# A change to a kernel

A Trainium2 kernel in Tile for eight cores. Each change is traced through the code before it is run; then its result is given, and at the end why.

## The inputs

From the reference program:

~~~python
D_MODEL = 1024
BATCH = 1
SEQ = 512
DEPTH = 1
DEC_BATCH = 1
DEC_SEQ = 1024
PAST_LEN = 128
N_FOURIER_GROUPS = 4
FOURIER_GROUP_DIM = 128
FOURIER_WIDTH = N_FOURIER_GROUPS * FOURIER_GROUP_DIM
N_RET_HEADS = 8
RET_QK_DIM = 64
RET_V_DIM = 128
RET_QK_WIDTH = N_RET_HEADS * RET_QK_DIM
RET_V_WIDTH = N_RET_HEADS * RET_V_DIM
CHUNK = 128
ROPE_THETA = 10000.0
D_FF = 2816
CONV_WIDTH = 3
NORM_EPS = 1e-6
GN_EPS = 1e-5
IN_SPLITS = [FOURIER_WIDTH, RET_QK_WIDTH, RET_QK_WIDTH, RET_V_WIDTH, RET_V_WIDTH, D_MODEL, D_MODEL]
IN_WIDTH = sum(IN_SPLITS)
kernel_name = "hybrid_fnet_retention_convglu_encoder"
_drawn_inputs = setup_float32
def setup_float32(seed: int = 0) -> dict:
    key = jax.random.key(0)
    ks = jax.random.split(key, 16)
    f32 = jnp.float32
    gamma0 = 1.0 - 2.0 ** (-5.0 - np.arange(N_RET_HEADS, dtype=np.float32))
    logit0 = jnp.asarray(np.log(gamma0 / (1.0 - gamma0)).astype(np.float32))
    decay_logit = logit0[None, None, :] + 0.05 * jax.random.normal(ks[7], (DEPTH, 2, N_RET_HEADS), f32)
    return {
        "x_prompt": jax.random.normal(ks[0], (BATCH, SEQ, D_MODEL), f32),
        "x_sample": jax.random.normal(ks[1], (DEC_BATCH, DEC_SEQ, D_MODEL), f32),
        "norm1_g": 1.0 + 0.02 * jax.random.normal(ks[2], (DEPTH, D_MODEL), f32),
        "w_in": jax.random.normal(ks[3], (DEPTH, D_MODEL, IN_WIDTH), f32) * D_MODEL ** -0.5,
        "w_four_proj": jax.random.normal(ks[4], (DEPTH, FOURIER_WIDTH, D_MODEL), f32) * FOURIER_WIDTH ** -0.5,
        "w_ret_proj": jax.random.normal(ks[5], (DEPTH, RET_V_WIDTH, D_MODEL), f32) * RET_V_WIDTH ** -0.5,
        "w_out": jax.random.normal(ks[6], (DEPTH, D_MODEL, D_MODEL), f32) * D_MODEL ** -0.5,
        "ret_decay_logit": decay_logit,
        "norm2_g": 1.0 + 0.02 * jax.random.normal(ks[8], (DEPTH, D_MODEL), f32),
        "w_up": jax.random.normal(ks[9], (DEPTH, D_MODEL, 2 * D_FF), f32) * D_MODEL ** -0.5,
        "conv_w": jax.random.normal(ks[10], (DEPTH, CONV_WIDTH, D_FF), f32) * CONV_WIDTH ** -0.5,
        "conv_b": 0.01 * jax.random.normal(ks[11], (DEPTH, D_FF), f32),
        "w_down": jax.random.normal(ks[12], (DEPTH, D_FF, D_MODEL), f32) * D_FF ** -0.5,
        "final_norm_g": 1.0 + 0.02 * jax.random.normal(ks[13], (D_MODEL,), f32),
    }
def setup_float32(seed=0):
    import zlib
    import numpy as np
    out = dict(_drawn_inputs(seed))
    spreads = {}
    factors = {'norm1_g': 3.409, 'norm2_g': 4.077, 'conv_b': 23.395, 'final_norm_g': 7.509}
    for name, (base, spread) in spreads.items():
        noise = np.random.default_rng([zlib.crc32(name.encode()), seed]).standard_normal(out[name].shape)
        drawn = base * np.exp(spread * noise) if base else spread * noise
        out[name] = __import__('jax').numpy.asarray(drawn.astype(out[name].dtype))
    for name, factor in factors.items():
        out[name] = (out[name] * factor).astype(out[name].dtype)
    return out
def setup_inputs():
    return {k: jnp.asarray(v).astype(jnp.bfloat16) for k, v in setup_float32(0).items()}
~~~

## The kernel

This version passes the check below. Parts that the changes do not touch are left out, as marked.

~~~python
import math
import ml_dtypes
import numpy as np
import concourse.bass as bass
import concourse.tile as tile
from concourse import mybir
from concourse.libnrt import (
    PhysicalAddress,
    get_dma_mask_from_physical,
    logical_to_physical_core_id,
)
BF = mybir.dt.bfloat16
F32 = mybir.dt.float32
I32 = mybir.dt.int32
AF = mybir.ActivationFunctionType
OP = mybir.AluOpType
AX = mybir.AxisListType
NCOL = 1542
# ... lines 19 to 22 left out
def _tables():
# ... lines 24 to 28 left out
    rope = np.concatenate([cq, cq, c, c, -sq, sq, -s, s], axis=1)
    t["rope"] = rope.reshape(8, 128, 256).transpose(1, 0, 2).astype(ml_dtypes.bfloat16)
    def seq(n):
        a = 2 * np.pi * ((np.arange(n)[:, None] * np.arange(n)[None, :]) % n) / n
        k = n // 128
        tab = np.stack([np.cos(a), -np.sin(a)], 0).reshape(2, k, 128, n)
        return tab.transpose(2, 0, 1, 3).astype(ml_dtypes.bfloat16)
    t["fs"] = seq(512)
    t["fp"] = seq(256)
    p1 = 2 * np.pi * np.arange(512) / 1024
    p2 = 2 * np.pi * np.arange(256) / 512
    tw = np.concatenate(
        [np.cos(p1).reshape(4, 128), np.cos(p2).reshape(2, 128), np.sin(p1).reshape(4, 128), np.sin(p2).reshape(2, 128)], 0
    )
    t["tw"] = tw.T.astype(np.float32)
    a = 2 * np.pi * ((np.arange(128)[:, None] * np.arange(128)[None, :]) % 128) / 128
    cc, ss = np.cos(a) / math.sqrt(128), np.sin(a) / math.sqrt(128)
    t["ch"] = np.concatenate(
        [cc[:, :64], ss[:, :64], cc[:, 64:], ss[:, 64:]], 1
    ).astype(ml_dtypes.bfloat16)
# ... lines 49 to 56 stand in the diff
    taken = 0
    out = {}
    order = sorted(range(8), key=lambda r: bin(get_dma_mask_from_physical(src_phys, dst_phys[r])).count("1"))
    for r in order:
        free = get_dma_mask_from_physical(src_phys, dst_phys[r]) & ~taken
        es = [e for e in range(16) if free >> e & 1][:2]
        assert len(es) == 2
        m = sum(1 << e for e in es)
# ... lines 65 to 67 left out
def kernel(tc: tile.TileContext, ins: dict, outs: list) -> None:
    nc = tc.nc
    tabs = {k: nc.inline_tensor(v, name="tab_" + k) for k, v in _tables().items()}
    x_p, x_s = ins["x_prompt"], ins["x_sample"]
    w_in = ins["w_in"]
    pid = nc.partition_id()
# ... lines 74 to 76 left out
    ):
        A1, A2, BB, CC = 0, 49408, 49408 + 90112, 49408 + 90112 + 49152
        cnt = [0]
        def at(off, shape, dt, name):
            return big.tile(shape, dt, name=name, offset=off)
        class Bump:
            def __init__(self, off, end):
                self.off, self.end = off, end
            def __call__(self, shape, dt, name):
                n = int(np.prod(shape[1:])) * mybir.dt.size(dt)
                n = (n + 31) // 32 * 32
                t = at(self.off, shape, dt, name)
                self.off += n
                assert self.off <= self.end, (name, self.off, self.end)
                return t
        def mm(shape=(128, 512)):
            cnt[0] += 1
            return ps.tile(list(shape), F32, name=f"mm{cnt[0]}", tag="mm", bufs=5)
        def tr():
            cnt[0] += 1
            return ps.tile([128, 8, 128], BF, name=f"tr{cnt[0]}", tag="tr", bufs=3)
        c = Bump(CC, CC + 24128)
        ident = c([128, 128], BF, "ident")
        ones = c([128, 128], BF, "ones")
        vecs = c([128, 128], F32, "vecs")
        xo = c([128, 8, 196], BF, "xo")
        uo = c([128, 8, 196], BF, "uo")
        sgr = c([128, 8, 196], BF, "sgr")
        ta = c([128, 8, 196], BF, "ta")
# ... lines 106 to 113 stand in the diff
        o_raw = a.off
        wf = a([128, 8, 128], BF, "wf")
        wqk = a([128, 8, 128], BF, "wqk")
        wv = a([128, 8, 128], BF, "wv")
        qq = at(o_raw, [128, 12, 128], BF, "qq")
        zk = at(o_raw + 3072, [128, 12, 128], BF, "zk")
# ... lines 120 to 148 stand in the diff
        rbuf = a([128, NCOL], BF, "rbuf")
        wg = [at(BB + 8192 * i, [128, 8, 512], BF, f"wg{i}") for i in range(6)]
        wfour = at(A1 + 24672, [128, 4, 1024], BF, "wfour")
        wret = at(A1 + 24672 + 8192, [128, 8, 1024], BF, "wret")
        wout = at(A1, [128, 8, 1024], BF, "wout")
        sc = nc.scalar
        sy = nc.sync
# ... lines 156 to 197 stand in the diff
            y0 = ti.bitcast(F32)
            src = y0
            for _ in range(2):
                ve.tensor_tensor(out=t, in0=src, in1=src, op=OP.mult)
# ... lines 202 to 262 stand in the diff
            for k in range(8):
                pe.transpose(p[:, k, :], xt[t][:, 128 * k : 128 * (k + 1)], ident[:])
            sc.activation(out=sqs[:], in_=xt[t][:], func=AF.Square, accum_out=ssq[:, t : t + 1])
            ve.tensor_copy(out=xT[:, :, coff[t] : coff[t] + 128], in_=p[:])
        def rst(lo, hi):
# ... lines 268 to 274 stand in the diff
                pe.matmul(
                    p[:, 0:384], lhsT=xT[:, k, coff[t] : coff[t] + 128], rhs=wall[:, k, :], start=k == 0, stop=k == 7
                )
            sc.activation(out=proj[:, t, :], in_=p[:, 0:384], func=AF.Copy, scale=rstd[:, t : t + 1])
        rcnt = [0]
        def ropes(t0, c0):
            a_, b_ = rtmp[2 * (rcnt[0] % 2)], rtmp[2 * (rcnt[0] % 2) + 1]
            rcnt[0] += 1
            src = proj[:, t0 : t0 + 4, 128:256]
            ve.tensor_tensor(out=a_[:], in0=src, in1=rope[:, c0 : c0 + 4, 0:128], op=OP.mult)
            s5 = proj[:, t0 : t0 + 4, 128:256].rearrange("p t (a h d) -> p t a h d", a=2, h=2)
            r5 = rope[:, c0 : c0 + 4, 128:256].rearrange("p t (a h d) -> p t a h d", a=2, h=2)
            b5 = b_[:].rearrange("p t (a h d) -> p t a h d", a=2, h=2)
# ... lines 288 to 299 stand in the diff
            p = tr()
            for i in range(4):
# ... lines 302 to 316 stand in the diff
            )
        def ret_states(t0, n):
            kvs = []
            for g in range(n // 4):
                p = mm()
                for i in range(4):
                    t = t0 + 4 * g + i
                    pe.matmul(p[:, 128 * i : 128 * (i + 1)], lhsT=kfb[:, t, :], rhs=proj[:, t, 256:384], start=True, stop=True)
                kvs.append(p)
            def kv(i, lo):
                return kvs[i // 4][lo : lo + 64, 128 * (i % 4) : 128 * (i % 4 + 1)]
            for i in range(n - 1):
                ve.scalar_tensor_tensor(
                    out=S[0:64, t0 + i + 1, :], in0=S[0:64, t0 + i, :], scalar=g128[0:64], in1=kv(i, 0), op0=OP.mult, op1=OP.add
                )
                b = n - 1 - i
                ve.scalar_tensor_tensor(
                    out=S[64:128, t0 + b - 1, :], in0=S[64:128, t0 + b, :], scalar=g128[64:128], in1=kv(b, 64),
                    op0=OP.mult, op1=OP.add,
                )
            sc.activation(out=Sb[:, t0 : t0 + n, :], in_=S[:, t0 : t0 + n, :], func=AF.Copy)
        ocnt = [0]
        def ret_out(t0):
            u = ocnt[0] % 2
            ocnt[0] += 1
            o = mm()
            for i in range(4):
                t = t0 + i
                sl = o[:, 128 * i : 128 * (i + 1)]
                pe.matmul(sl, lhsT=sT[:, t, :], rhs=proj[:, t, 256:384], start=True, stop=False)
# ... lines 347 to 363 stand in the diff
            f0 = proj[:, t0 : t0 + h, 0:128]
            f1 = proj[:, t0 + h : t0 + n, 0:128]
            lc, ls = lhsC[:, l0 : l0 + h, :], lhsS[:, l0 : l0 + h, :]
            ve.tensor_tensor(out=lc[:, :, 0:64], in0=f0[:, :, 0:64], in1=f1[:, :, 0:64], op=OP.add)
            ve.tensor_tensor(out=ls[:, :, 0:64], in0=f0[:, :, 64:128], in1=f1[:, :, 64:128], op=OP.add)
            o, m1, m2 = (ftm[:, i, 0:h, :] for i in range(3))
            gp.tensor_tensor(out=o, in0=f0, in1=f1, op=OP.subtract)
            ve.tensor_tensor(out=m1, in0=o, in1=tw[:, l0 : l0 + h].unsqueeze(2).to_broadcast([128, h, 128]), op=OP.mult)
            ve.tensor_tensor(out=m2, in0=o, in1=tw[:, 6 + l0 : 6 + l0 + h].unsqueeze(2).to_broadcast([128, h, 128]), op=OP.mult)
            ve.tensor_tensor(out=lc[:, :, 64:128], in0=m1[:, :, 0:64], in1=m2[:, :, 64:128], op=OP.subtract)
            ve.tensor_tensor(out=ls[:, :, 64:128], in0=m2[:, :, 0:64], in1=m1[:, :, 64:128], op=OP.add)
            p = mm()
            N = 64 * n
            for k in range(h):
                pe.matmul(p[:, 0:N], lhsT=lc[:, k, :], rhs=tab[:, 0, k, :], start=k == 0, stop=False)
                pe.matmul(p[:, 0:N], lhsT=ls[:, k, :], rhs=tab[:, 1, k, :], start=False, stop=k == h - 1)
            yv = ybuf[:, s0 : s0 + 2 * N].rearrange("p (m two) -> p m two", two=2)
# ... lines 381 to 412 stand in the diff
            for arm in tc.SwitchCoreId([mybir.EngineType.Pool], n=256):
                h = arm.logical % 8
                base = arm.logical - h
                phys = [logical_to_physical_core_id(base + r, node_id_4=arm.node_id_4, trn_type="TRN2") for r in range(8)]
                masks = _a2a_masks(arm.pa.phys, phys)
                trs = []
                for r in range(8):
                    pa = PhysicalAddress.from_phys(phys[r])
                    def dst(ap):
                        return bass.Dst(ap, rid=pa.rid, pnc=pa.pnc, write_sem=cc.sems[0].sem)
                    hp = 64 * (h % 2)
                    ps0, ss0 = PB - 1 + 64 * r, SB - 1 + 128 * r
                    trs.append(
                        bass.RemoteDMATransfer(
                            dma_engine_mask=masks[r],
                            pieces=[
                                ([ybuf[:, ps0 : ps0 + 66]], [dst(yrecv[hp : hp + 64, h // 2, 0:66])]),
                                ([ybuf[:, ss0 : ss0 + 130]], [dst(yrecv[hp : hp + 64, h // 2, 66:196])]),
                                ([rbuf[:, ps0 : ps0 + 66]], [dst(rrecv[:, h, 0:66])]),
                                ([rbuf[:, ss0 : ss0 + 130]], [dst(rrecv[:, h, 66:196])]),
                            ],
                            alu_op=bass.HOSTGEN_ALU_COPY,
                        )
# ... lines 436 to 459 stand in the diff
                mt = m + e
                for k in range(8):
                    pe.matmul(
                        p[:, 196 * e : 196 * (e + 1)], lhsT=wg[mt // 4][:, k, 128 * (mt % 4) : 128 * (mt % 4 + 1)],
                        rhs=uo[:, k, :], start=k == 0, stop=k == 7,
                    )
            dst_t = (sgr, ta, tb)[m // 8]
            j = m % 8
            p3 = p[:, 0:392].rearrange("p (e n) -> p e n", e=2)
            sc.activation(out=dst_t[:, j : j + 2, :], in_=p3, func=AF.Tanh, scale=0.5)
            if m < 8:
# ... lines 471 to 481 stand in the diff
                pe.matmul(p[:, 0:196], lhsT=wfour[:, k, 128 * m : 128 * (m + 1)], rhs=yrecv[:, k, :], start=k == 0, stop=k == 3)
            for k in range(8):
# ... lines 484 to 503 stand in the diff
            g = at(A2 + 8192 * i, [128, 8, 256], BF, f"wug{i}")
            v = at(A2 + 8192 * i + 4096, [128, 8, 256], BF, f"wuv{i}")
            sy.dma_start(out=g[:], in_=wu_k[:, :, 256 * i : 256 * (i + 1)])
            sy.dma_start(out=v[:], in_=wu_k[:, :, 2816 + 256 * i : 2816 + 256 * (i + 1)])
            wu.append((g, v))
        wd = []
        wd_k = ins["w_down"][0].rearrange("(k p) n -> p k n", p=128)
        for i in range(11):
            d = at(A1 + 4096 * i, [128, 2, 1024], BF, f"wd{i}")
# ... lines 513 to 532 stand in the diff
            for k in range(8):
# ... lines 534 to 599 stand in the diff
~~~

## The check

Each version is built for the chip and then run in the instruction-level simulator with its race detector on. The run must end, and the outputs must be finite and agree with the reference within bounds. A version can fail by a data race, a semaphore race, a deadlock, NaN or inf, wrong values, a read of memory that it has not written, or a refusal by the build. The simulator fills memory that was never written with NaN and refuses most reads of bytes that still belong to an earlier tile. Tile gives a tile its slot at its first write; tiles of one tag take their slots in the order in which the code first writes them, while other ready work may be reordered; a deadlock over slots is found when the kernel is built.

## Change 1, to the kernel above

~~~diff
--- before.py
+++ after.py
@@ -49,8 +49,9 @@
     j = np.arange(128)[:, None].astype(np.float64)
     i = np.arange(128)[None, :].astype(np.float64)
     eq = np.where(j < 64, i + 1, 128 - i)
-    pos = np.concatenate([eq, np.maximum(i - j, 0), np.maximum(j - i, 0), 127 - j, j], 1)
+    pos = np.concatenate([eq, np.maximum(i - j, 0), np.maximum(j - i, 0), 127 - j, j, t.pop("tw")], 1)
     t["pos"] = pos.astype(np.float32)
+    t["pair"] = (np.equal.outer(np.arange(128) % 64, np.arange(128) % 64) / 1024).astype(np.float32)
     t["id"] = np.eye(128).astype(ml_dtypes.bfloat16)
     return t
 def _a2a_masks(src_phys, dst_phys):
@@ -106,8 +107,10 @@
         tb = c([128, 8, 196], BF, "tb")
         yrecv = c([128, 4, 196], BF, "yrecv")
         rrecv = c([128, 8, 196], BF, "rrecv")
-        fing = c([128, 1024], BF, "fing")
-        small = c([128, 64], F32, "small")
+        fing = c([128, 512], BF, "fing")
+        small = c([128, 128], F32, "small")
+        pair = c([128, 128], F32, "pair")
+        lgb = c([128, 2], BF, "lgb")
         xT = at(A1, [128, 8, NCOL], BF, "xT")
         xt = [at(A1 + 24672 + 2048 * i, [128, 1024], BF, f"xt{i}") for i in range(12)]
         a = Bump(A2, A2 + 90112)
@@ -120,29 +123,32 @@
         o_t = a.off
         wfT = a([128, 8, 128], BF, "wfT")
         vrows = a([128, 128], BF, "vrows")
+        vrows1 = a([128, 128], BF, "vrows1")
         chn = a([128, 128], BF, "chn")
         kfb = a([128, 12, 128], BF, "kfb")
         wall = a([128, 8, 384], BF, "wall")
         fsT = a([128, 2, 4, 512], BF, "fsT")
         fpT = a([128, 2, 2, 256], BF, "fpT")
-        tw = a([128, 12], F32, "tw")
         lhsC = a([128, 6, 128], BF, "lhsC")
         lhsS = a([128, 6, 128], BF, "lhsS")
         ftm = a([128, 3, 4, 128], BF, "ftm")
         rope = a([128, 8, 256], BF, "rope")
         rtmp = [a([128, 4, 128], BF, f"rtmp{i}") for i in range(4)]
-        pos = a([128, 386], F32, "pos")
+        pos = a([128, 398], F32, "pos")
+        tw = pos[:, 386:398]
+        own_r = a([128, 3, 196], F32, "own_r")
+        own_i = a([128, 196], F32, "own_i")
+        dtm = a([128, 128], F32, "dtm")
         qdec = a([128, 128], BF, "qdec")
         dmat = a([128, 128], BF, "dmat")
         proj = a([128, 12, 384], BF, "proj")
-        qqT = a([128, 12, 128], BF, "qqT")
-        zkT = a([128, 12, 128], BF, "zkT")
+        qkT = a([128, 3, 8, 128], BF, "qkT")
         qfbT = a([128, 12, 128], BF, "qfbT")
         sT = a([128, 12, 128], BF, "sT")
         S = a([128, 12, 128], F32, "S")
         Sb = a([128, 12, 128], BF, "Sb")
         o_osq = a.off
-        osq = [a([128, 4, 128], F32, f"osq{i}") for i in range(2)]
+        osq = [a([128, 4, 128], BF, f"osq{i}") for i in range(2)]
         sqs = at(o_osq, [128, 1024], BF, "sqs")
         rtok = [a([128, 4, 128], BF, f"rtok{i}") for i in range(2)]
         ybuf = a([64, NCOL], BF, "ybuf")
@@ -156,42 +162,45 @@
         ve = nc.vector
         gp = nc.gpsimd
         pe = nc.tensor
-        sy.dma_start(out=ident[:], in_=tabs["id"][:, :])
-        for i in range(8):
-            sy.dma_start(out=xt[i][:], in_=x_s[0, 128 * i : 128 * (i + 1), :])
-        for i in range(4):
-            sy.dma_start(out=xt[8 + i][:], in_=x_p[0, 128 * i : 128 * (i + 1), :])
-        ve.memset(vrows[:], 0.0)
-        sc.dma_start(out=vrows[0:8, :], in_=ins["norm1_g"][0].rearrange("(k p) -> k p", p=128))
-        sc.dma_start(out=vrows[8:16, :], in_=ins["norm2_g"][0].rearrange("(k p) -> k p", p=128))
-        sc.dma_start(out=vrows[16:82, :], in_=ins["conv_w"][0].flatten().rearrange("(k p) -> k p", p=128))
-        sc.dma_start(out=vrows[82:104, :], in_=ins["conv_b"][0].rearrange("(k p) -> k p", p=128))
-        w_k = w_in[0].rearrange("(k p) n -> p k n", p=128)
-        sc.dma_start(out=wf[:], in_=w_k[:, :, bass.ds((pid // 2) * 128, 128)])
-        sc.dma_start(out=wqk[:, :, 0:64], in_=w_k[:, :, bass.ds(pid * 64 + 512, 64)])
-        sc.dma_start(out=wqk[:, :, 64:128], in_=w_k[:, :, bass.ds(pid * 64 + 1024, 64)])
-        sc.dma_start(out=wv[:], in_=w_k[:, :, bass.ds(pid * 128 + 1536, 128)])
-        sc.dma_start(out=chn[:], in_=tabs["ch"][:, bass.ds((pid % 2) * 128, 128)])
-        lgx = small[:, 0:2]
-        lgb = at(CC + 24064, [128, 2], BF, "lgb")
-        sc.dma_start(out=lgb[:], in_=ins["ret_decay_logit"][0].rearrange("a b -> b a").to_broadcast([128, 2]))
-        sc.dma_start(out=pos[:], in_=tabs["pos"][:, :])
-        sc.dma_start(out=rope[:], in_=tabs["rope"][:, :, :])
-        sc.dma_start(out=tw[:], in_=tabs["tw"][:, :])
-        sc.dma_start(out=fsT[:], in_=tabs["fs"][:, :, :, :])
-        sc.dma_start(out=fpT[:], in_=tabs["fp"][:, :, :, :])
-        sc.dma_start(out=fing[:], in_=ins["final_norm_g"].rearrange("(o n) -> o n", o=1).to_broadcast([128, 1024]))
-        ve.memset(ones[:], 1.0)
-        gp.memset(zk[:], 0.0)
         gp.memset(S[:], 0.0)
         for lo, hi in ((0, 2), (514, 516), (1540, 1542)):
             gp.memset(xT[:, :, lo:hi], 0.0)
             gp.memset(ybuf[:, lo:hi], 0.0)
             gp.memset(rbuf[:, lo:hi], 0.0)
-        for i in range(6):
+        w_k = w_in[0].rearrange("(k p) n -> p k n", p=128)
+        ve.memset(vrows1[:], 0.0)
+        ve.memset(ones[:], 1.0)
+        ve.memset(vrows[:], 0.0)
+        sc.dma_start(out=vrows1[0:8, :], in_=ins["norm1_g"][0].rearrange("(k p) -> k p", p=128))
+        sc.dma_start(out=lgb[:], in_=ins["ret_decay_logit"][0].rearrange("a b -> b a").to_broadcast([128, 2]))
+        sc.dma_start(out=wf[:], in_=w_k[:, :, bass.ds((pid // 2) * 128, 128)])
+        sc.dma_start(out=wqk[:, :, 0:64], in_=w_k[:, :, bass.ds(pid * 64 + 512, 64)])
+        sc.dma_start(out=wqk[:, :, 64:128], in_=w_k[:, :, bass.ds(pid * 64 + 1024, 64)])
+        sc.dma_start(out=wv[:], in_=w_k[:, :, bass.ds(pid * 128 + 1536, 128)])
+        sy.dma_start(out=ident[:], in_=tabs["id"][:, :])
+        for i in range(3):
+            sy.dma_start(out=xt[i][:], in_=x_s[0, 128 * i : 128 * (i + 1), :])
+        sy.dma_start(out=chn[:], in_=tabs["ch"][:, bass.ds((pid % 2) * 128, 128)])
+        for i in range(3, 5):
+            sy.dma_start(out=xt[i][:], in_=x_s[0, 128 * i : 128 * (i + 1), :])
+        sy.dma_start(out=pos[:], in_=tabs["pos"][:, :])
+        for i in range(5, 8):
+            sy.dma_start(out=xt[i][:], in_=x_s[0, 128 * i : 128 * (i + 1), :])
+        sy.dma_start(out=rope[:], in_=tabs["rope"][:, :, :])
+        for i in range(4):
+            sy.dma_start(out=xt[8 + i][:], in_=x_p[0, 128 * i : 128 * (i + 1), :])
+        sy.dma_start(out=wg[0][:], in_=w_k[:, :, 2560:3072])
+        sy.dma_start(out=fsT[:], in_=tabs["fs"][:, :, :, :])
+        sy.dma_start(out=wg[1][:], in_=w_k[:, :, 3072:3584])
+        sy.dma_start(out=fpT[:], in_=tabs["fp"][:, :, :, :])
+        sy.dma_start(out=vrows[8:16, :], in_=ins["norm2_g"][0].rearrange("(k p) -> k p", p=128))
+        sy.dma_start(out=vrows[16:82, :], in_=ins["conv_w"][0].flatten().rearrange("(k p) -> k p", p=128))
+        sy.dma_start(out=vrows[82:104, :], in_=ins["conv_b"][0].rearrange("(k p) -> k p", p=128))
+        for i in range(2, 6):
             sy.dma_start(out=wg[i][:], in_=w_k[:, :, 2560 + 512 * i : 2560 + 512 * (i + 1)])
         sy.dma_start(out=wfour[:], in_=ins["w_four_proj"][0].rearrange("(k p) n -> p k n", p=128))
         sy.dma_start(out=wret[:], in_=ins["w_ret_proj"][0].rearrange("(k p) n -> p k n", p=128))
+        sy.dma_start(out=wout[:], in_=ins["w_out"][0].rearrange("(k p) n -> p k n", p=128))
         ncount = [0]
         def newton(y, v, t, ti):
             ve.tensor_scalar(out=ti, in0=v.bitcast(I32), scalar1=-0.5, scalar2=float(0x5F3759DF), op0=OP.mult, op1=OP.add)
@@ -202,61 +211,71 @@
                 ve.scalar_tensor_tensor(out=t, in0=t, scalar=-0.5, in1=v, op0=OP.mult, op1=OP.mult)
                 ve.scalar_tensor_tensor(out=y, in0=t, scalar=1.5, in1=src, op0=OP.add, op1=OP.mult)
                 src = y
-        vp = tr()
-        pe.transpose(vp[:, 0, :], vrows[:], ident[:])
-        ve.tensor_copy(out=vecs[:], in_=vp[:, 0, :])
-        g1 = vecs[:, 0:8]
+        g1 = vecs[:, 104:112]
         g2 = vecs[:, 8:16]
+        lgx = small[:, 0:2]
+        lab = small[:, 2:4]
+        lg = small[:, 4:6]
+        lgq = small[:, 6:7]
+        kd = small[:, 7:9]
+        g128 = small[:, 9:10]
         ve.tensor_copy(out=lgx, in_=lgb[:])
-        lab = small[:, 2:4]
         ve.tensor_scalar(out=lab, in0=lgx, scalar1=-1.0, scalar2=None, op0=OP.mult)
         ve.tensor_tensor(out=lab, in0=lab, in1=lgx, op=OP.min)
         sc.activation(out=lab, in_=lab, func=AF.Exp)
         sc.activation(out=lab, in_=lab, func=AF.Ln, bias=1.0)
-        lg = small[:, 4:6]
         ve.scalar_tensor_tensor(out=lg, in0=lgx, scalar=0.0, in1=lab, op0=OP.min, op1=OP.subtract)
-        lgq = small[:, 6:7]
         ve.tensor_copy(out=lgq[0:64], in_=lg[0:64, 0:1])
         ve.tensor_copy(out=lgq[64:128], in_=lg[64:128, 1:2])
-        dtm = at(o_osq + 2048, [128, 128], F32, "dtm")
-        sc.activation(out=qdec[:], in_=pos[:, 0:128], func=AF.Exp, scale=lgq)
-        ve.tensor_scalar(out=dtm[:], in0=pos[:, 128:256], scalar1=lg[:, 0:1], scalar2=None, op0=OP.mult)
-        ve.scalar_tensor_tensor(out=dtm[:], in0=pos[:, 256:384], scalar=lg[:, 1:2], in1=dtm[:], op0=OP.mult, op1=OP.add)
-        sc.activation(out=dmat[:], in_=dtm[:], func=AF.Exp)
-        kd = small[:, 7:9]
-        sc.activation(out=kd[:, 0:1], in_=pos[:, 384:385], func=AF.Exp, scale=lg[:, 0:1])
-        sc.activation(out=kd[:, 1:2], in_=pos[:, 385:386], func=AF.Exp, scale=lg[:, 1:2])
-        g128 = small[:, 9:10]
         sc.activation(out=g128, in_=lgq, func=AF.Exp, scale=128.0)
-        wp = tr()
-        for k in range(8):
-            pe.transpose(wp[:, k, :], wf[:, k, :], ident[:])
-        ve.tensor_copy(out=wfT[:], in_=wp[:])
-        for half in range(2):
-            wm = mm()
-            for k in range(4):
-                pe.matmul(wm[:, 128 * k : 128 * (k + 1)], lhsT=wfT[:, 4 * half + k, :], rhs=chn[:], start=True, stop=True)
-            ve.tensor_tensor(
-                out=wall[:, 4 * half : 4 * half + 4, 0:128],
-                in0=wm[:].rearrange("p (k n) -> p k n", k=4),
-                in1=g1[:, 4 * half : 4 * half + 4].unsqueeze(2).to_broadcast([128, 4, 128]),
-                op=OP.mult,
+        def decay():
+            sc.activation(out=qdec[:], in_=pos[:, 0:128], func=AF.Exp, scale=lgq)
+            ve.tensor_scalar(out=dtm[:], in0=pos[:, 128:256], scalar1=lg[:, 0:1], scalar2=None, op0=OP.mult)
+            ve.scalar_tensor_tensor(
+                out=dtm[:], in0=pos[:, 256:384], scalar=lg[:, 1:2], in1=dtm[:], op0=OP.mult, op1=OP.add
             )
-        ve.tensor_tensor(
-            out=wall[:, :, 128:256], in0=wqk[:], in1=g1.unsqueeze(2).to_broadcast([128, 8, 128]), op=OP.mult
-        )
+            sc.activation(out=dmat[:], in_=dtm[:], func=AF.Exp)
+            sc.activation(out=kd[:, 0:1], in_=pos[:, 384:385], func=AF.Exp, scale=lg[:, 0:1])
+            sc.activation(out=kd[:, 1:2], in_=pos[:, 385:386], func=AF.Exp, scale=lg[:, 1:2])
         vmean = small[:, 16:24]
-        ve.tensor_reduce(out=vmean, in_=wv[:], axis=AX.X, op=OP.add)
-        ve.tensor_scalar(out=vmean, in0=vmean, scalar1=1.0 / 128, scalar2=None, op0=OP.mult)
-        for k in range(8):
-            ve.tensor_scalar(
-                out=wall[:, k, 256:384], in0=wv[:, k, :], scalar1=vmean[:, k : k + 1], scalar2=g1[:, k : k + 1],
-                op0=OP.subtract, op1=OP.mult,
-            )
+        def wall_prep():
+            vp = tr()
+            pe.transpose(vp[:, 0, :], vrows1[:], ident[:])
+            ve.tensor_copy(out=g1, in_=vp[:, 0, 0:8])
+            wp = tr()
+            for k in range(8):
+                pe.transpose(wp[:, k, :], wf[:, k, :], ident[:])
+            ve.tensor_copy(out=wfT[:], in_=wp[:])
+            for half in range(2):
+                wm = mm()
+                for k in range(4):
+                    pe.matmul(
+                        wm[:, 128 * k : 128 * (k + 1)], lhsT=wfT[:, 4 * half + k, :], rhs=chn[:], start=True, stop=True
+                    )
+                ve.tensor_tensor(
+                    out=wall[:, 4 * half : 4 * half + 4, 0:128],
+                    in0=wm[:].rearrange("p (k n) -> p k n", k=4),
+                    in1=g1[:, 4 * half : 4 * half + 4].unsqueeze(2).to_broadcast([128, 4, 128]),
+                    op=OP.mult,
+                )
+            for k in range(8):
+                ve.tensor_scalar(
+                    out=wall[:, k, 128:256], in0=wqk[:, k, :], scalar1=g1[:, k : k + 1], scalar2=None, op0=OP.mult
+                )
+            ve.tensor_reduce(out=vmean, in_=wv[:], axis=AX.X, op=OP.add)
+            ve.tensor_scalar(out=vmean, in0=vmean, scalar1=1.0 / 128, scalar2=None, op0=OP.mult)
+            for k in range(8):
+                ve.tensor_scalar(
+                    out=wall[:, k, 256:384], in0=wv[:, k, :], scalar1=vmean[:, k : k + 1], scalar2=g1[:, k : k + 1],
+                    op0=OP.subtract, op1=OP.mult,
+                )
+        def vecs_prep():
+            vp = tr()
+            pe.transpose(vp[:, 0, :], vrows[:], ident[:])
+            ve.tensor_copy(out=vecs[:, 0:104], in_=vp[:, 0, 0:104])
         ssq = small[:, 24:36]
         rstd = small[:, 36:48]
-        nt = small[:, 48:52]
-        nti = small[:, 52:56]
+        scr = iter(range(56, 128, 4))
         coff = [SB + 128 * i for i in range(8)] + [PB + 128 * i for i in range(4)]
         def xpose(t):
             p = tr()
@@ -268,7 +287,8 @@
             ve.tensor_scalar(
                 out=ssq[:, lo:hi], in0=ssq[:, lo:hi], scalar1=1.0 / 1024, scalar2=1e-6, op0=OP.mult, op1=OP.add
             )
-            newton(rstd[:, lo:hi], ssq[:, lo:hi], nt[:, 0 : hi - lo], nti[:, 0 : hi - lo].bitcast(I32))
+            q0, q1 = next(scr), next(scr)
+            newton(rstd[:, lo:hi], ssq[:, lo:hi], small[:, q0 : q0 + 4], small[:, q1 : q1 + 4].bitcast(I32))
         def project(t):
             p = mm()
             for k in range(8):
@@ -288,12 +308,12 @@
             for h in range(2):
                 ve.tensor_tensor(out=b5[:, :, :, h, :], in0=s5[:, :, :, 1 - h, :], in1=r5[:, :, :, h, :], op=OP.mult)
             ve.tensor_tensor(out=qq[:, t0 : t0 + 4, 0:64], in0=a_[:, :, 0:64], in1=b_[:, :, 0:64], op=OP.add)
-            ve.tensor_copy(out=qq[:, t0 : t0 + 4, 64:128], in_=qq[:, t0 : t0 + 4, 0:64])
+            ve.tensor_tensor(out=qq[:, t0 : t0 + 4, 64:128], in0=a_[:, :, 0:64], in1=b_[:, :, 0:64], op=OP.add)
             ve.tensor_tensor(out=zk[:, t0 : t0 + 4, 64:128], in0=a_[:, :, 64:128], in1=b_[:, :, 64:128], op=OP.add)
-            ve.tensor_scalar(
+            gp.tensor_scalar(
                 out=kfb[:, t0 : t0 + 4, 0:64], in0=zk[:, t0 : t0 + 4, 64:128], scalar1=kd[:, 0:1], scalar2=None, op0=OP.mult
             )
-            ve.tensor_scalar(
+            gp.tensor_scalar(
                 out=kfb[:, t0 : t0 + 4, 64:128], in0=zk[:, t0 : t0 + 4, 64:128], scalar1=kd[:, 1:2], scalar2=None, op0=OP.mult
             )
         def ret_scores(t0):
@@ -302,15 +322,15 @@
                 pe.transpose(p[:, i, :], qq[:, t0 + i, :], ident[:])
             for i in range(4):
                 pe.transpose(p[:, 4 + i, :], zk[:, t0 + i, :], ident[:])
-            sc.activation(out=qqT[:, t0 : t0 + 4, :], in_=p[:, 0:4, :], func=AF.Copy)
-            sc.activation(out=zkT[:, t0 : t0 + 4, :], in_=p[:, 4:8, :], func=AF.Copy)
+            g = t0 // 4
+            sc.activation(out=qkT[:, g, :, :], in_=p[:], func=AF.Copy)
             ve.tensor_tensor(
-                out=qfbT[:, t0 : t0 + 4, :], in0=qqT[:, t0 : t0 + 4, :],
+                out=qfbT[:, t0 : t0 + 4, :], in0=qkT[:, g, 0:4, :],
                 in1=qdec[:].unsqueeze(1).to_broadcast([128, 4, 128]), op=OP.mult,
             )
             s = mm()
             for i in range(4):
-                pe.matmul(s[:, 128 * i : 128 * (i + 1)], lhsT=zkT[:, t0 + i, :], rhs=qqT[:, t0 + i, :], start=True, stop=True)
+                pe.matmul(s[:, 128 * i : 128 * (i + 1)], lhsT=qkT[:, g, 4 + i, :], rhs=qkT[:, g, i, :], start=True, stop=True)
             ve.tensor_tensor(
                 out=sT[:, t0 : t0 + 4, :], in0=s[:].rearrange("p (t n) -> p t n", t=4),
                 in1=dmat[:].unsqueeze(1).to_broadcast([128, 4, 128]), op=OP.mult,
@@ -347,17 +367,17 @@
                 pe.matmul(sl, lhsT=qfbT[:, t, :], rhs=Sb[:, t, :], start=False, stop=True)
             o3 = o[:].rearrange("p (t n) -> p t n", t=4)
             sc.activation(out=osq[u][:], in_=o3, func=AF.Square)
-            v = small[:, 56:60]
+            qs = [next(scr) for _ in range(4)]
+            v, r, n0, n1 = (small[:, q : q + 4] for q in qs)
             ve.tensor_reduce(out=v, in_=osq[u][:], axis=AX.X, op=OP.add)
             ve.tensor_scalar(out=v, in0=v, scalar1=1.0 / 128, scalar2=1e-5, op0=OP.mult, op1=OP.add)
-            r = small[:, 60:64]
-            newton(r, v, nt[:], nti[:].bitcast(I32))
+            newton(r, v, n0, n1.bitcast(I32))
             ve.tensor_tensor(out=rtok[u][:], in0=o3, in1=r.unsqueeze(2).to_broadcast([128, 4, 128]), op=OP.mult)
             p = tr()
             for i in range(4):
                 pe.transpose(p[:, i, :], rtok[u][:, i, :], ident[:])
             sc.activation(
-                out=rbuf[:, coff[t0] : coff[t0] + 512], in_=p[:, 0:4, :].rearrange("p t n -> p (t n)"), func=AF.Copy
+                out=rbuf[:, coff[t0] : coff[t0] + 512], in_=p[:, 0:4, :].rearrange("p t n -> p (t n)"), func=AF.Copy, scale=0.5
             )
         def fourier(t0, n, tab, l0, s0):
             h = n // 2
@@ -381,32 +401,53 @@
             scale = 1.0 / math.sqrt(2 * N)
             sc.activation(out=yv[:, :, 0], in_=p[0:64, 0:N], func=AF.Copy, scale=scale)
             ve.tensor_scalar(out=yv[:, :, 1], in0=p[64:128, 0:N], scalar1=scale, scalar2=None, op0=OP.mult)
-        for t in range(4):
+        xosq = tb
+        def rsq_cols(v_ps):
+            v, t, y = own_r[:, 0, :], own_r[:, 1, :], own_r[:, 2, :]
+            ve.tensor_scalar(out=v, in0=v_ps, scalar1=1.0 / 1024, scalar2=1e-6, op0=OP.mult, op1=OP.add)
+            newton(y, v, t, own_i[:].bitcast(I32))
+            return y
+        def own_uo():
+            gp.tensor_tensor(out=xosq[:], in0=xo[:], in1=xo[:], op=OP.mult)
+            vo = mm()
+            for k in range(8):
+                pe.matmul(vo[:, 0:196], lhsT=ones[:], rhs=xosq[:, k, :], start=k == 0, stop=k == 7)
+            ro = rsq_cols(vo[:, 0:196])
+            gp.tensor_tensor(out=uo[:], in0=xo[:], in1=g1.unsqueeze(2).to_broadcast([128, 8, 196]), op=OP.mult)
+            gp.tensor_tensor(out=uo[:], in0=uo[:], in1=ro.unsqueeze(1).to_broadcast([128, 8, 196]), op=OP.mult)
+        for t in range(2):
+            xpose(t)
+        wall_prep()
+        for t in range(2, 4):
             xpose(t)
         rst(0, 4)
+        gp.memset(zk[:, :, 0:64], 0.0)
         for t in range(4, 8):
             xpose(t)
             project(t - 4)
         rst(4, 8)
+        decay()
         ropes(0, 0)
-        ret_scores(0)
         for t in range(8, 12):
             xpose(t)
             project(t - 4)
         rst(8, 12)
         ve.tensor_copy(out=xo[:, :, 0:66], in_=xT[:, :, bass.ds(pid * 64 + PB - 1, 66)])
         ve.tensor_copy(out=xo[:, :, 66:196], in_=xT[:, :, bass.ds(pid * 128 + SB - 1, 130)])
+        ret_scores(0)
         ropes(4, 4)
-        ret_states(0, 8)
-        ret_scores(4)
         for t in range(8, 12):
             project(t)
+        ret_scores(4)
+        ret_states(0, 8)
+        ropes(8, 0)
         fourier(0, 8, fsT, 0, SB)
+        ret_scores(8)
+        ret_states(8, 4)
+        vecs_prep()
+        own_uo()
         ret_out(0)
         ret_out(4)
-        ropes(8, 0)
-        ret_states(8, 4)
-        ret_scores(8)
         fourier(8, 4, fpT, 4, PB)
         ret_out(8)
         with tc.collective(replica_groups=[list(range(8))], shared_outs=[yrecv[:], rrecv[:]], sems=1) as cc:
@@ -436,24 +477,6 @@
                     )
                 cc.remote_dma_fused(trs)
             cc.wait_inc(cc.sems[0], 16, acquire=[yrecv[:], rrecv[:]])
-        xsq = at(BB, [128, 8, 196], BF, "xsq")
-        own_r = at(o_osq, [128, 3, 196], F32, "own_r")
-        def rsq_cols(v_ps):
-            v, t, y = own_r[:, 0, :], own_r[:, 1, :], own_r[:, 2, :]
-            ve.tensor_scalar(out=v, in0=v_ps, scalar1=1.0 / 1024, scalar2=1e-6, op0=OP.mult, op1=OP.add)
-            ti = own_i[:].bitcast(I32)
-            newton(y, v, t, ti)
-            return y
-        own_i = at(o_osq + 2368, [128, 196], F32, "own_i")
-        o_own2 = A2 + 90112
-        xosq = at(o_t, [128, 8, 196], BF, "xosq")
-        gp.tensor_tensor(out=xosq[:], in0=xo[:], in1=xo[:], op=OP.mult)
-        vo = mm()
-        for k in range(8):
-            pe.matmul(vo[:, 0:196], lhsT=ones[:], rhs=xosq[:, k, :], start=k == 0, stop=k == 7)
-        ro = rsq_cols(vo[:, 0:196])
-        for k in range(8):
-            ve.scalar_tensor_tensor(out=uo[:, k, :], in0=xo[:, k, :], scalar=g1[:, k : k + 1], in1=ro, op0=OP.mult, op1=OP.mult)
         for m in range(0, 24, 2):
             p = mm()
             for e in range(2):
@@ -471,11 +494,13 @@
                 ve.scalar_tensor_tensor(
                     out=sgr[:, j : j + 2, :], in0=sgr[:, j : j + 2, :], scalar=1.0, in1=p3, op0=OP.add, op1=OP.mult
                 )
-        sy.dma_start(out=wout[:], in_=ins["w_out"][0].rearrange("(k p) n -> p k n", p=128))
-        for k in range(8):
-            ve.scalar_tensor_tensor(
-                out=rrecv[:, k, :], in0=rrecv[:, k, :], scalar=0.5, in1=sgr[:, k, :], op0=OP.mult, op1=OP.mult
-            )
+        b = Bump(BB, BB + 49152)
+        hT = b([128, 22, 194], BF, "hT")
+        recv = [b([128, 8, 512], BF, f"recv{i}") for i in range(3)]
+        for i in range(3):
+            gp.memset(recv[i][:], 0.0)
+        for k in range(0, 8, 4):
+            ve.tensor_tensor(out=rrecv[:, k : k + 4, :], in0=rrecv[:, k : k + 4, :], in1=sgr[:, k : k + 4, :], op=OP.mult)
         for m in range(8):
             p = mm()
             for k in range(4):
@@ -484,20 +509,15 @@
                 pe.matmul(p[:, 196:392], lhsT=wret[:, k, 128 * m : 128 * (m + 1)], rhs=rrecv[:, k, :], start=k == 0, stop=k == 7)
             ve.scalar_tensor_tensor(out=ta[:, m, :], in0=ta[:, m, :], scalar=1.0, in1=p[:, 0:196], op0=OP.add, op1=OP.mult)
             ve.scalar_tensor_tensor(out=tb[:, m, :], in0=tb[:, m, :], scalar=1.0, in1=p[:, 196:392], op0=OP.add, op1=OP.mult)
-            gp.tensor_tensor(out=ta[:, m, :], in0=ta[:, m, :], in1=tb[:, m, :], op=OP.add)
+            ve.tensor_tensor(out=ta[:, m, :], in0=ta[:, m, :], in1=tb[:, m, :], op=OP.add)
         x2 = xo
-        vn = mm()
         for m in range(8):
             p = mm()
             for k in range(8):
                 pe.matmul(p[:, 0:196], lhsT=wout[:, k, 128 * m : 128 * (m + 1)], rhs=ta[:, k, :], start=k == 0, stop=k == 7)
             ve.scalar_tensor_tensor(out=x2[:, m, :], in0=p[:, 0:196], scalar=0.5, in1=xo[:, m, :], op0=OP.mult, op1=OP.add)
-            gp.tensor_tensor(out=tb[:, m, :], in0=x2[:, m, :], in1=x2[:, m, :], op=OP.mult)
-        for m in range(8):
-            pe.matmul(vn[:, 0:196], lhsT=ones[:], rhs=tb[:, m, :], start=m == 0, stop=m == 7)
-        r2 = rsq_cols(vn[:, 0:196])
-        for k in range(8):
-            ve.scalar_tensor_tensor(out=uo[:, k, :], in0=x2[:, k, :], scalar=g2[:, k : k + 1], in1=r2, op0=OP.mult, op1=OP.mult)
+            sc.activation(out=uo[:, m, :], in_=x2[:, m, :], func=AF.Copy, scale=g2[:, m : m + 1])
+            sc.activation(out=tb[:, m, :], in_=x2[:, m, :], func=AF.Square)
         wu = []
         wu_k = ins["w_up"][0].rearrange("(k p) n -> p k n", p=128)
         for i in range(11):
@@ -513,20 +533,21 @@
             wd.append(d)
         for i in (6, 7, 8, 9, 10, 0, 1, 2, 3, 4, 5):
             sy.dma_start(out=wd[i][:], in_=wd_k[:, 2 * i : 2 * i + 2, :])
-        b = Bump(BB + 3200, BB + 49152)
-        hT = b([128, 22, 194], BF, "hT")
-        recvS = b([128, 8, 1024], BF, "recvS")
-        recvP = b([128, 4, 1024], BF, "recvP")
-        outS = b([128, 1024], BF, "outS")
-        outP = b([64, 1024], BF, "outP")
+        fg = ins["final_norm_g"].rearrange("(h n) -> h n", h=2)
+        for h in range(2):
+            sy.dma_start(out=fing[64 * h : 64 * h + 64, :], in_=fg[h : h + 1, :].to_broadcast([64, 512]))
+        sy.dma_start(out=pair[:], in_=tabs["pair"][:, :])
+        outb = [b([128, 512], BF, f"outb{i}") for i in range(3)]
         fsq = b([128, 512], BF, "fsq")
         hgs = [b([128, 196], BF, f"hg{i}") for i in range(3)]
         hcs = [b([128, 194], BF, f"hc{i}") for i in range(3)]
         ges = [b([128, 194], BF, f"ge{i}") for i in range(3)]
-        fsm = b([128, 16], F32, "fsm")
-        gp.memset(recvS[:], 0.0)
-        gp.memset(recvP[:], 0.0)
-        for i in range(22):
+        fsm = b([128, 32], F32, "fsm")
+        r2s = b([128, 3, 196], F32, "r2s")
+        r2i = b([128, 196], F32, "r2i")
+        r2b = b([128, 196], BF, "r2b")
+        r2 = r2s[:, 2, :]
+        def up_mm(i):
             g, v = wu[i // 2]
             cs = slice(128 * (i % 2), 128 * (i % 2) + 128)
             p = mm()
@@ -534,66 +555,79 @@
                 pe.matmul(p[:, 0:196], lhsT=g[:, k, cs], rhs=uo[:, k, :], start=k == 0, stop=k == 7)
             for k in range(8):
                 pe.matmul(p[:, 196:392], lhsT=v[:, k, cs], rhs=uo[:, k, :], start=k == 0, stop=k == 7)
+            return p
+        def up_post(i, p):
             hg, hc, ge = hgs[i % 3], hcs[i % 3], ges[i % 3]
             def cw(j):
                 return vecs[:, 16 + 22 * j + i : 17 + 22 * j + i]
-            sc.activation(out=hg[:], in_=p[:, 0:196], func=AF.Copy)
-            ve.tensor_scalar(out=hc[:], in0=hg[:, 0:194], scalar1=cw(0), scalar2=None, op0=OP.mult)
-            ve.scalar_tensor_tensor(out=hc[:], in0=hg[:, 1:195], scalar=cw(1), in1=hc[:], op0=OP.mult, op1=OP.add)
+            ve.tensor_tensor(out=hg[:], in0=p[:, 0:196], in1=r2, op=OP.mult)
+            sc.activation(out=hc[:], in_=hg[:, 1:195], func=AF.Identity, scale=cw(1), bias=vecs[:, 82 + i : 83 + i])
+            ve.scalar_tensor_tensor(out=hc[:], in0=hg[:, 0:194], scalar=cw(0), in1=hc[:], op0=OP.mult, op1=OP.add)
             ve.scalar_tensor_tensor(out=hc[:], in0=hg[:, 2:196], scalar=cw(2), in1=hc[:], op0=OP.mult, op1=OP.add)
-            sc.activation(out=ge[:], in_=hc[:], func=AF.Gelu, bias=vecs[:, 82 + i : 83 + i])
+            sc.activation(out=ge[:], in_=hc[:], func=AF.Gelu)
+            gp.tensor_tensor(out=ge[:], in0=ge[:], in1=r2b[:, 1:195], op=OP.mult)
             ve.tensor_tensor(out=hT[:, i, :], in0=ge[:], in1=p[:, 197:391], op=OP.mult)
-        def down(rows, hsl, xsl, dst, fs0):
-            pp = []
-            for hf in range(2):
-                p = mm()
-                for i in range(22):
+        p0 = up_mm(0)
+        vn = mm()
+        for m in range(8):
+            pe.matmul(vn[:, 0:196], lhsT=ones[:], rhs=tb[:, m, :], start=m == 0, stop=m == 7)
+        ve.tensor_scalar(out=r2s[:, 0, :], in0=vn[:, 0:196], scalar1=1.0 / 1024, scalar2=1e-6, op0=OP.mult, op1=OP.add)
+        newton(r2, r2s[:, 0, :], r2s[:, 1, :], r2i[:].bitcast(I32))
+        ve.tensor_copy(out=r2b[:], in_=r2)
+        up_post(0, p0)
+        for i in range(1, 22):
+            up_post(i, up_mm(i))
+        def down(bi, h0):
+            p = mm()
+            ob = outb[bi]
+            for m in range(4):
+                for hf in range(2):
                     pe.matmul(
-                        p[0:rows, :], lhsT=hT[:, i, hsl], rhs=wd[i // 2][:, i % 2, 512 * hf : 512 * (hf + 1)],
-                        start=i == 0, stop=False,
+                        p[64 * hf : 64 * hf + 64, 128 * m : 128 * (m + 1)], lhsT=x2[:, 4 * hf + m, h0 + 1 : h0 + 65],
+                        rhs=ident[:], start=m == 0, stop=False,
                     )
-                for m in range(4):
+            for i in range(22):
+                for hf in range(2):
                     pe.matmul(
-                        p[0:rows, 128 * m : 128 * (m + 1)], lhsT=x2[:, 4 * hf + m, xsl], rhs=ident[:], start=False, stop=m == 3
+                        p[64 * hf : 64 * hf + 64, :], lhsT=hT[:, i, h0 : h0 + 64],
+                        rhs=wd[i // 2][:, i % 2, 512 * hf : 512 * (hf + 1)], start=False, stop=i == 21,
                     )
-                sc.activation(out=fsq[0:rows, :], in_=p[0:rows, :], func=AF.Square, accum_out=fsm[0:rows, fs0 + hf : fs0 + hf + 1])
-                pp.append(p)
-            v = fsm[0:rows, fs0 + 2 : fs0 + 3]
-            ve.tensor_tensor(out=v, in0=fsm[0:rows, fs0 : fs0 + 1], in1=fsm[0:rows, fs0 + 1 : fs0 + 2], op=OP.add)
-            ve.tensor_scalar(out=v, in0=v, scalar1=1.0 / 1024, scalar2=1e-6, op0=OP.mult, op1=OP.add)
-            y = fsm[0:rows, fs0 + 3 : fs0 + 4]
-            newton(y, v, fsm[0:rows, fs0 + 4 : fs0 + 5], fsm[0:rows, fs0 + 5 : fs0 + 6].bitcast(I32))
-            for hf in range(2):
-                cs = slice(512 * hf, 512 * (hf + 1))
-                ve.scalar_tensor_tensor(
-                    out=dst[0:rows, cs], in0=pp[hf][0:rows, :], scalar=y, in1=fing[0:rows, cs], op0=OP.mult, op1=OP.mult
-                )
-        down(64, slice(0, 64), slice(1, 65), outP, 0)
-        down(128, slice(66, 194), slice(67, 195), outS, 8)
-        with tc.collective(
-            replica_groups=[list(range(8))], shared_outs=[recvS[:], recvP[:]], sems=1, alternate_barrier_sems=True
-        ) as cc:
-            for arm in tc.SwitchCoreId([mybir.EngineType.Pool], n=256):
-                r = arm.logical % 8
-                base = arm.logical - r
-                phys = [logical_to_physical_core_id(base + q, node_id_4=arm.node_id_4, trn_type="TRN2") for q in range(8)]
-                pa = PhysicalAddress.from_phys(phys[0])
-                def dst(ap):
-                    return bass.Dst(ap, rid=pa.rid, pnc=pa.pnc, write_sem=cc.sems[0].sem)
-                cc.remote_dma_fused(
-                    [
-                        bass.RemoteDMATransfer(
-                            dma_engine_mask=get_dma_mask_from_physical(arm.pa.phys, phys[0]),
-                            pieces=[
-                                ([outP[:]], [dst(recvP[64 * (r % 2) : 64 * (r % 2) + 64, r // 2, :])]),
-                                ([outS[:]], [dst(recvS[:, r, :])]),
-                            ],
-                            alu_op=bass.HOSTGEN_ALU_COPY,
-                        )
+            f = [fsm[:, 8 * bi + q : 8 * bi + q + 1] for q in range(6)]
+            sc.activation(out=fsq[:], in_=p[:], func=AF.Square, accum_out=f[0])
+            q = mm()
+            pe.matmul(q[:, 0:1], lhsT=pair[:], rhs=f[0], start=True, stop=True)
+            ve.tensor_scalar(out=f[1], in0=q[:, 0:1], scalar1=1e-6, scalar2=None, op0=OP.add)
+            newton(f[2], f[1], f[3], f[4].bitcast(I32))
+            ve.scalar_tensor_tensor(out=ob[:], in0=p[:], scalar=f[2], in1=fing[:], op0=OP.mult, op1=OP.mult)
+            rv = recv[bi]
+            with tc.collective(
+                replica_groups=[list(range(8))], shared_outs=[rv[:]], sems=1, alternate_barrier_sems=True
+            ) as cc:
+                for arm in tc.SwitchCoreId([mybir.EngineType.Pool], n=256):
+                    r = arm.logical % 8
+                    base = arm.logical - r
+                    phys = [
+                        logical_to_physical_core_id(base + q, node_id_4=arm.node_id_4, trn_type="TRN2") for q in range(8)
                     ]
-                )
-                if r == 0:
-                    tot = sum(bin(get_dma_mask_from_physical(q, phys[0])).count("1") for q in phys)
-                    cc.wait_inc(cc.sems[0], tot, acquire=[recvS[:], recvP[:]])
-        sy.dma_start(out=outs[0][0].rearrange("(j p) n -> p j n", p=128), in_=recvP[:])
-        sc.dma_start(out=outs[1][0].rearrange("(j p) n -> p j n", p=128), in_=recvS[:])
+                    pa = PhysicalAddress.from_phys(phys[0])
+                    d = bass.Dst(rv[:, r, :], rid=pa.rid, pnc=pa.pnc, write_sem=cc.sems[0].sem)
+                    cc.remote_dma_fused(
+                        [
+                            bass.RemoteDMATransfer(
+                                dma_engine_mask=get_dma_mask_from_physical(arm.pa.phys, phys[0]),
+                                srcs=[ob[:]], dsts=[d], alu_op=bass.HOSTGEN_ALU_COPY,
+                            )
+                        ]
+                    )
+                    if r == 0:
+                        tot = sum(bin(get_dma_mask_from_physical(q, phys[0])).count("1") for q in phys)
+                        cc.wait_inc(cc.sems[0], tot, acquire=[rv[:]])
+            if bi == 0:
+                ov = outs[0][0].rearrange("(r t) (h c) -> h t r c", t=64, h=2)
+            else:
+                ov = outs[1][0].rearrange("(r e t) (h c) -> e h t r c", t=64, e=2, h=2)[bi - 1]
+            for h, eng in ((0, sy), (1, sc)):
+                eng.dma_start(out=ov[h], in_=rv[64 * h : 64 * h + 64, :, :])
+        down(0, 0)
+        down(1, 66)
+        down(2, 130)
~~~

### Trace

1. Hunks in order.
- Tables: `tw` is folded into `pos` (398 columns); an fp32 `pair` is added.
- CC region: `fing` is halved, `small` is doubled, `pair` and `lgb` are added.
- A2 region: `vrows1`, `own_r`, `own_i`, `dtm` and `qkT` are added; `osq` becomes bf16.
- Loads are reordered, `wout` moves up, and the `zk` memset moves.
- Weight preparation is put into functions, and `scr` hands out scratch columns.
- `ropes`, `ret_scores` and `ret_out` get small edits; `own_uo` is hoisted.
- The schedule is reordered.
- `xsq` is removed; `hT` and three `recv` tiles sit at BB.
- `r2` is applied after the up projection.
- `down` handles 64 tokens with two column halves and one collective each, three in all; stores change.

2. Does CC fit in 24128? ident 256, ones 256, vecs 512, five tiles of 3136 (15680), yrecv 1568, rrecv 3136, fing 1024, small 512, pair 512, lgb 32 give 23488. It fits.

3. Does A2 fit in 90112? Raw weights 6144; wfT 8192; vrows, vrows1, chn 8960; kfb 12032; wall 18176; fsT 26368; fpT 28416; lhsC, lhsS 31488; ftm 34560; rope 38656; rtmp 42752; pos (1600) 44352; own_r (2368) 46720; own_i (800) 47520; dtm 48032; qdec, dmat 48544; proj 57760; qkT 63904; qfbT 66976; sT 70048; S 76192; Sb 79264; osq 81312; rtok 83360; ybuf (3104) 86464; rbuf 89568. That leaves 544 bytes. `sqs`, 2048 bytes, covers exactly the two `osq` tiles, and the last `xpose` precedes the first `ret_out`.

4. BB: hT 8544, recv to 33120, outb 36192, fsq 37216, nine small tiles 40960, fsm 41088, r2s 43456, r2i 44256, r2b 44672, under 49152. The memsets of `recv` come after the loop over m that last reads `wg`.

5. Is `tw` right? `pos` has 128+128+128+1+1 = 386 columns, then 12 from `t.pop("tw")`, already set. `tw = pos[:, 386:398]` matches.

6. Does `scr` run out? `range(56, 128, 4)` has 18 entries. Three `rst` calls take 6 and three `ret_out` calls take 12. The last group is 124:128, inside 128 columns. The iterator ends exactly empty.

7. `g1 = vecs[:, 104:112]` is written in `wall_prep` from `vp[:, 0, 0:8]`, the transposed rows 0:8 of `vrows1`. `vecs_prep` fills 0:104; conv_b uses 82..103, the taps 16..81, g2 8..15. Both sources are cleared before their loads. All readers of columns 0:104 come after `vecs_prep`.

8. Is `zk` whole? The memset writes 0:64 of all 12 tiles, after `wall_prep` has used `wqk` and `wv`, whose bytes it shares; `ropes` writes 64:128. `qq` gets both halves from sums. `kfb` is written on gp from SBUF with `kd`, which `decay()` sets before `ropes(0, 0)`. No PSUM operand reaches GpSimd.

9. Order: `project(0..3)` follow `rst(0, 4)`; `ropes(4, 4)` follows `project(7)`; `project(8..11)` follow `rst(8, 12)` and precede `ropes(8, 0)`. `ret_states(0, 8)` needs kfb 0..7, written; `ret_out(0)` needs Sb and sT, written. `qkT[:, g]` slots 0:4 hold q and 4:8 hold k, as `p` was laid out.

10. Can the early `wout` load deadlock? It shares bytes with `xT`, first written by the memsets above it. Its release waits for `project(11)` and the `xo` copies. Those need `xt`, `wall`, `rstd`, all loaded by DMAs ahead of it on sy or on sc. Nothing behind `wout` on sy is needed by them, so no cycle arises. Tag mm: `p0` is held while `vn` is taken, two of five slots.

11. Values in `own_uo`: xo squared, summed by ones, then xo·g1·ro; `tb` is scratch here and Tanh rewrites it after the matmuls read it. The factor 0.5 moved from rrecv to the `rbuf` copy, once only.

12. Up projection: `uo` = x2·g2 without r2. `hg` = p·r2 per token; the gelu output times `r2b[:, 1:195]` and `p[:, 197:391]` supplies r2 for the value half. Taps: centre 1:195, now with the bias, left 0:194, right 2:196; the windows are as before. At a zero halo token v = 1e-6 and r2 is near 1000, but p is 0, hence finite zero. `r2s` plane 2 is written by newton before any reader.

13. `down` flags: hf=0, m=0 with start clears the bank's bits on quadrants 0 and 1, hf=1 on quadrants 2 and 3. By the PSUM page of the Trainium skill the clear is per bank × quadrant written, and a clear bit means overwrite. So m=1..3 with start=False overwrite new columns on clear bits, after which all 512 columns are set and the 22 `wd` products add. The halves write disjoint partitions of one bank from different column tiles, with all rows in use, so no row-tile conflict arises.

14. Token slices: h0=0 reads hT 0:64 and x2 1:65; h0=66 reads 66:130 and 67:131; h0=130 reads 130:194 and 131:195, the last valid columns. `pair` adds partitions t and t+64, divided by 1024, so both halves get the full row's mean. fp32 operands, one output column in its own mm bank. `fing` halves match partitions 64h. `fsm` reaches column 21 of 32.

15. Stores: partition is 64h+t, middle index r. The prompt view "(r t) (h c)" and the sample view "(r e t) (h c)" at e = bi-1 cover 512 and 1024 rows once.

16. Can the three collectives collide? Each has its own `recv` and `outb`, so no payload byte is reused. The root waits for `tot`, summed over all masks, and acquires `rv`; other cores read their memset zeros. Could a fast core's ready signal for the third meet a slower core's wait in the second? `alternate_barrier_sems=True` stands on all three. If the flag alternates two sets, a core reaches the set again only after an intervening barrier that every core entered. If it names one fixed set, increments could mix. Its definition is not printed, and the Trainium skill does not say; this stays a risk, not a finding.

17. `osq` in bf16 feeds a reduce with an fp32 output; rounding of squares averages over 128 terms. `uo` is rounded once more in `own_uo`; both are small beside bf16 weights.

18. Weighing: no printed line gives a fault. The riskiest new access is the column-tiled accumulation in `down`, closed by `start=m == 0` for each hf on its own quadrants. The chained collectives remain the main doubt, with a semaphore race the likeliest failure. The forecast is that the version will pass.

Verdict before the run: it passes the check (chance of passing: 69 in 100).

### Result

The version passed the check.

## Why change 1 passed

A near version deadlocked:

~~~text
concourse.bass_interp.DeadlockException: Deadlock detected!
Tile tr8_317 (needed by I-318, InstMatmult from kernel.py::283) is waiting for a slot of tag 'tr' of pool 'ps' (bufs=3); all of that tag's slots are held by tr1_241, tr2_252, tr7_306.
Tile recv0_1591 (needed by I-2224, InstRemoteDMABroadcastHostgenTriggerAnt from kernel.py::601) is waiting for a slot of tag 'offset=148064 bytes=8192 bufs=1 align_bytes=32' of pool 'big' (bufs=1); live tiles on the bytes of that tag's free slots: wg1_175, wg2_176.
[cut]
~~~

From that version to this one:

~~~diff
--- before.py
+++ after.py
@@ -163,4 +163,9 @@
         gp = nc.gpsimd
         pe = nc.tensor
+        gp.memset(S[:], 0.0)
+        for lo, hi in ((0, 2), (514, 516), (1540, 1542)):
+            gp.memset(xT[:, :, lo:hi], 0.0)
+            gp.memset(ybuf[:, lo:hi], 0.0)
+            gp.memset(rbuf[:, lo:hi], 0.0)
         w_k = w_in[0].rearrange("(k p) n -> p k n", p=128)
         ve.memset(vrows1[:], 0.0)
@@ -197,9 +202,4 @@
         sy.dma_start(out=wret[:], in_=ins["w_ret_proj"][0].rearrange("(k p) n -> p k n", p=128))
         sy.dma_start(out=wout[:], in_=ins["w_out"][0].rearrange("(k p) n -> p k n", p=128))
-        gp.memset(S[:], 0.0)
-        for lo, hi in ((0, 2), (514, 516), (1540, 1542)):
-            gp.memset(xT[:, :, lo:hi], 0.0)
-            gp.memset(ybuf[:, lo:hi], 0.0)
-            gp.memset(rbuf[:, lo:hi], 0.0)
         ncount = [0]
         def newton(y, v, t, ti):
@@ -495,4 +495,9 @@
                     out=sgr[:, j : j + 2, :], in0=sgr[:, j : j + 2, :], scalar=1.0, in1=p3, op0=OP.add, op1=OP.mult
                 )
+        b = Bump(BB, BB + 49152)
+        hT = b([128, 22, 194], BF, "hT")
+        recv = [b([128, 8, 512], BF, f"recv{i}") for i in range(3)]
+        for i in range(3):
+            gp.memset(recv[i][:], 0.0)
         for k in range(0, 8, 4):
             ve.tensor_tensor(out=rrecv[:, k : k + 4, :], in0=rrecv[:, k : k + 4, :], in1=sgr[:, k : k + 4, :], op=OP.mult)
@@ -505,5 +510,5 @@
             ve.scalar_tensor_tensor(out=ta[:, m, :], in0=ta[:, m, :], scalar=1.0, in1=p[:, 0:196], op0=OP.add, op1=OP.mult)
             ve.scalar_tensor_tensor(out=tb[:, m, :], in0=tb[:, m, :], scalar=1.0, in1=p[:, 196:392], op0=OP.add, op1=OP.mult)
-            gp.tensor_tensor(out=ta[:, m, :], in0=ta[:, m, :], in1=tb[:, m, :], op=OP.add)
+            ve.tensor_tensor(out=ta[:, m, :], in0=ta[:, m, :], in1=tb[:, m, :], op=OP.add)
         x2 = xo
         for m in range(8):
@@ -533,7 +538,4 @@
             sy.dma_start(out=fing[64 * h : 64 * h + 64, :], in_=fg[h : h + 1, :].to_broadcast([64, 512]))
         sy.dma_start(out=pair[:], in_=tabs["pair"][:, :])
-        b = Bump(BB, BB + 49152)
-        hT = b([128, 22, 194], BF, "hT")
-        recv = [b([128, 8, 512], BF, f"recv{i}") for i in range(3)]
         outb = [b([128, 512], BF, f"outb{i}") for i in range(3)]
         fsq = b([128, 512], BF, "fsq")
~~~

The place most likely to break is the early `wout` load. `wout` and `xT` both start at `A1`: 16384 and 24672 bytes. By the check's text a tile takes its slot at its first write, and tiles of one tag are first written in code order. The sizes differ, so these two tiles are not of one tag as the message writes tags; that code order also decides between such overlays is read from this pair of versions.

In this version `gp.memset(xT[:, :, lo:hi], 0.0)` stands above every load. `xT` therefore claims the bytes, and the `wout` load waits for its last readers, the `project` matmuls and the `xo` copies. None of these needs `wout`.

In the near version that memset came after the `wout` load. `wout` claimed the bytes first and keeps them until its matmuls have read it. Those matmuls need `ta`, which depends on the exchange and so on `xT`. `xT` could never be written.

The message fits, although its printed part names neither `xT` nor `wout`. By the shared counter, `tr1` and `tr2` are the first two `xpose` calls, and `tr7` and `tr8` the third and fourth. The held three are drained only by `ve.tensor_copy` into `xT`, so `tr8_317` finds all three slots taken. `recv0_1591` starts at 139520 + 8544 = 148064, inside `wg1`. That `wg1` and `wg2` are still live is likely a consequence, since their readers need `uo`, which comes from `xT`. Moving only the `xT` memsets was not run: the passing version also moves the memsets of `S`, `ybuf` and `rbuf` with them, creates `hT` and `recv` earlier, adds the `recv` memsets and moves one add from `gp` to `ve`, but none of these touches `xT` or its bytes. The near version produced no program.

The trace in hindsight. The forecast was right. Step 10 decided it: `wout` shares bytes with `xT`, "first written by the memsets above it", which is the very order the near version lacked.

One phrase there is false: "Those need `xt`, `wall`, `rstd`, all loaded by DMAs". Only `xt` is loaded; `wall` is computed in `wall_prep` and `rstd` by `newton`. Their inputs are loaded ahead of `wout`, so the conclusion stands.

The byte sums recount correctly: 23488, 89568 with 544 left, and 44672.

Step 16 rested on the unprinted meaning of `alternate_barrier_sems`. The pass shows that the simulator found no semaphore race in the three chained collectives; it settles nothing about the chip.

To carry over. When a load into a tile that overlays an earlier one is moved forward, check that the earlier tile's first write, even a small border memset, still stands above that load in the code. Otherwise the later tile claims the bytes, and its readers may depend on the tile it shuts out.
